# Modulation loops unrolled over depth and the first expert trip peeled on the tensor, scalar and vector engines, with zero-valued semaphore waits dropped

A Trainium2 kernel in raw Bass, reviewed for correctness before it was run.

## The reference

~~~python
import jax, jax.numpy as jnp
from jax import lax
import numpy as np
D_MODEL = 1024
BATCH = 1
SEQ = 256
DEPTH = 2
GRID_W = 64
CTX_LEN = 256
EPS = 1e-6
ROPE_BASE = 10000.0
BLOCK = 128
A_HEADS = 8
A_KV_HEADS = 2
A_HEAD_DIM = 64
A_GROUP = A_HEADS // A_KV_HEADS
WINDOW = 128
A_Q_W = A_HEADS * A_HEAD_DIM
A_KV_W = A_KV_HEADS * A_HEAD_DIM
B_HEADS = 8
B_NOPE_DIM = 64
B_ROPE_DIM = 32
B_V_DIM = 64
B_Q_RANK = 256
B_KV_RANK = 128
B_OUT_W = B_HEADS * B_V_DIM
N_EXPERTS = 16
N_GROUPS = 4
EXPERTS_PER_GROUP = N_EXPERTS // N_GROUPS
TOP_K = 2
D_EXPERT = 512
IN_WIDTHS = (A_Q_W, A_KV_W, A_KV_W, B_Q_RANK, B_KV_RANK, B_ROPE_DIM, D_MODEL, D_MODEL)
IN_OFFSETS = tuple(int(v) for v in np.cumsum(IN_WIDTHS)[:-1])
D_IN = sum(IN_WIDTHS)
kernel_name = 'hybrid_swa_mla_grouped_moe_diffusion_trunk'
def rmsnorm(x, g):
    xf = x.astype(jnp.float32)
    y = xf * lax.rsqrt(jnp.mean(xf * xf, axis=-1, keepdims=True) + EPS)
    return (y * g.astype(jnp.float32)).astype(x.dtype)
def modulate(h, shift, scale):
    return h * (1 + scale) + shift
def rope_tables(pos, dim):
    inv = ROPE_BASE ** (-jnp.arange(0, dim, 2, dtype=jnp.float32) / dim)
    ang = pos.astype(jnp.float32)[:, None] * inv[None, :]
    return jnp.cos(ang), jnp.sin(ang)
def rope_1d(x, cos, sin):
    half = x.shape[-1] // 2
    x1, x2 = x[..., :half], x[..., half:]
    c = cos[:, None, :].astype(x.dtype)
    s = sin[:, None, :].astype(x.dtype)
    return jnp.concatenate([x1 * c - x2 * s, x1 * s + x2 * c], axis=-1)
def rope_2d(x, rows, cols):
    d = x.shape[-1] // 2
    cr, sr = rope_tables(rows, d)
    cc, sc = rope_tables(cols, d)
    return jnp.concatenate([rope_1d(x[..., :d], cr, sr), rope_1d(x[..., d:], cc, sc)], axis=-1)
def softmax_with_sink(logits, sink):
    m = jnp.maximum(jnp.max(logits, axis=-1, keepdims=True), sink)
    e = jnp.exp(logits - m)
    return e / (jnp.sum(e, axis=-1, keepdims=True) + jnp.exp(sink - m))
def project(h, w_in, q_norm, w_uq, kv_norm, w_ukv):
    B, L, _ = h.shape
    q_a, k_a, v_a, c_q, c_kv, k_r, g_a, g_b = jnp.split(h @ w_in, IN_OFFSETS, axis=-1)
    q_a = q_a.reshape(B, L, A_HEADS, A_HEAD_DIM)
    k_a = k_a.reshape(B, L, A_KV_HEADS, A_HEAD_DIM)
    v_a = v_a.reshape(B, L, A_KV_HEADS, A_HEAD_DIM)
    q_b = (rmsnorm(c_q, q_norm) @ w_uq).reshape(B, L, B_HEADS, B_NOPE_DIM + B_ROPE_DIM)
    kv_b = (rmsnorm(c_kv, kv_norm) @ w_ukv).reshape(B, L, B_HEADS, B_NOPE_DIM + B_V_DIM)
    q_n, q_r = q_b[..., :B_NOPE_DIM], q_b[..., B_NOPE_DIM:]
    k_n, v_b = kv_b[..., :B_NOPE_DIM], kv_b[..., B_NOPE_DIM:]
    return q_a, k_a, v_a, q_n, q_r, k_n, k_r, v_b, g_a, g_b
def window_gqa_latent(q, k, v, k_ctx, v_ctx, sink):
    B, S = q.shape[:2]
    nb = S // BLOCK
    scale = A_HEAD_DIM ** -0.5
    pad = ((0, 0), (BLOCK, BLOCK), (0, 0), (0, 0))
    kp, vp = jnp.pad(k, pad), jnp.pad(v, pad)
    s_sink = sink.astype(jnp.float32).reshape(A_KV_HEADS, A_GROUP)[None, :, :, None, None]
    qb = jnp.moveaxis(q.reshape(B, nb, BLOCK, A_KV_HEADS, A_GROUP, A_HEAD_DIM), 1, 0)
    def one_block(args):
        n, q_n = args
        k_b = lax.dynamic_slice_in_dim(kp, n * BLOCK, 3 * BLOCK, axis=1)
        v_b = lax.dynamic_slice_in_dim(vp, n * BLOCK, 3 * BLOCK, axis=1)
        qi = n * BLOCK + jnp.arange(BLOCK)
        kj = (n - 1) * BLOCK + jnp.arange(3 * BLOCK)
        valid = (kj[None, :] >= 0) & (kj[None, :] < S) & (jnp.abs(qi[:, None] - kj[None, :]) <= WINDOW)
        s_b = jnp.einsum('bqkgd,bjkd->bkgqj', q_n, k_b).astype(jnp.float32) * scale
        s_b = jnp.where(valid, s_b, -jnp.inf)
        s_c = jnp.einsum('bqkgd,bckd->bkgqc', q_n, k_ctx).astype(jnp.float32) * scale
        p = softmax_with_sink(jnp.concatenate([s_b, s_c], axis=-1), s_sink).astype(v.dtype)
        return (jnp.einsum('bkgqj,bjkd->bqkgd', p[..., :3 * BLOCK], v_b)
                + jnp.einsum('bkgqc,bckd->bqkgd', p[..., 3 * BLOCK:], v_ctx))
    o = lax.map(one_block, (jnp.arange(nb), qb))
    return jnp.moveaxis(o, 0, 1).reshape(B, S, A_Q_W)
def gqa_context(q, k, v, sink):
    B, C = q.shape[:2]
    qg = q.reshape(B, C, A_KV_HEADS, A_GROUP, A_HEAD_DIM)
    s = jnp.einsum('bqkgd,bckd->bkgqc', qg, k).astype(jnp.float32) * (A_HEAD_DIM ** -0.5)
    s_sink = sink.astype(jnp.float32).reshape(A_KV_HEADS, A_GROUP)[None, :, :, None, None]
    p = softmax_with_sink(s, s_sink).astype(v.dtype)
    return jnp.einsum('bkgqc,bckd->bqkgd', p, v).reshape(B, C, A_Q_W)
def mla_scores(q_n, q_r, k_n, k_r):
    s = jnp.einsum('bqhd,bkhd->bhqk', q_n, k_n) + jnp.einsum('bqhr,bkr->bhqk', q_r, k_r)
    return s.astype(jnp.float32) * ((B_NOPE_DIM + B_ROPE_DIM) ** -0.5)
def mla_latent(q_n, q_r, k_n, k_r, v, k_n_ctx, k_r_ctx, v_ctx):
    B, S = q_n.shape[:2]
    nb = S // BLOCK
    kn_all = jnp.concatenate([k_n_ctx, k_n], axis=1)
    kr_all = jnp.concatenate([k_r_ctx, k_r], axis=1)
    v_all = jnp.concatenate([v_ctx, v], axis=1)
    def blocks(t):
        return jnp.moveaxis(t.reshape(B, nb, BLOCK, *t.shape[2:]), 1, 0)
    def one_block(args):
        qn_b, qr_b = args
        p = jax.nn.softmax(mla_scores(qn_b, qr_b, kn_all, kr_all), axis=-1).astype(v_all.dtype)
        return jnp.einsum('bhqk,bkhd->bqhd', p, v_all)
    o = lax.map(one_block, (blocks(q_n), blocks(q_r)))
    return jnp.moveaxis(o, 0, 1).reshape(B, S, B_OUT_W)
def mla_context(q_n, q_r, k_n, k_r, v):
    B, C = q_n.shape[:2]
    p = jax.nn.softmax(mla_scores(q_n, q_r, k_n, k_r), axis=-1).astype(v.dtype)
    return jnp.einsum('bhqk,bkhd->bqhd', p, v).reshape(B, C, B_OUT_W)
def merge(y_a, y_b, g_a, g_b, w_o_a, w_o_b, w_out):
    return (jax.nn.sigmoid(g_a) * (y_a @ w_o_a) + jax.nn.sigmoid(g_b) * (y_b @ w_o_b)) @ w_out
def mixer(h_lat, h_ctx, rows, cols, need_ctx, w_in, sink, q_norm, w_uq, kv_norm, w_ukv, w_o_a, w_o_b, w_out):
    qa, ka, va, qn, qr, kn, kr, vb, ga, gb = project(h_lat, w_in, q_norm, w_uq, kv_norm, w_ukv)
    qa_c, ka_c, va_c, qn_c, qr_c, kn_c, kr_c, vb_c, ga_c, gb_c = project(h_ctx, w_in, q_norm, w_uq, kv_norm, w_ukv)
    qa = rope_2d(qa, rows, cols)
    ka = rope_2d(ka, rows, cols)
    qr = rope_2d(qr, rows, cols)
    kr = rope_2d(kr[:, :, None, :], rows, cols)[:, :, 0, :]
    y_a = window_gqa_latent(qa, ka, va, ka_c, va_c, sink)
    y_b = mla_latent(qn, qr, kn, kr, vb, kn_c, kr_c, vb_c)
    out_lat = merge(y_a, y_b, ga, gb, w_o_a, w_o_b, w_out)
    if not need_ctx:
        return out_lat, None
    y_a_c = gqa_context(qa_c, ka_c, va_c, sink)
    y_b_c = mla_context(qn_c, qr_c, kn_c, kr_c, vb_c)
    out_ctx = merge(y_a_c, y_b_c, ga_c, gb_c, w_o_a, w_o_b, w_out)
    return out_lat, out_ctx
def grouped_moe(h, w_router, router_bias, w_gate, w_up, w_down):
    T = h.shape[0]
    scores = jax.nn.sigmoid(h.astype(jnp.float32) @ w_router.astype(jnp.float32))
    sel = scores + router_bias.astype(jnp.float32)
    grp_score = lax.top_k(sel.reshape(T, N_GROUPS, EXPERTS_PER_GROUP), TOP_K)[0].sum(-1)
    best = jnp.argmax(grp_score, axis=-1)
    in_group = (jnp.arange(N_EXPERTS) // EXPERTS_PER_GROUP)[None, :] == best[:, None]
    _, idx = lax.top_k(jnp.where(in_group, sel, -jnp.inf), TOP_K)
    w = jnp.take_along_axis(scores, idx, axis=-1)
    w = w / jnp.sum(w, axis=-1, keepdims=True)
    gates = jnp.sum(jax.nn.one_hot(idx, N_EXPERTS, dtype=jnp.float32) * w[..., None], axis=1)
    def expert(acc, xs):
        wg, wu, wd, g = xs
        y = (jax.nn.silu(h @ wg) * (h @ wu)) @ wd
        return acc + g[:, None].astype(h.dtype) * y, None
    out, _ = lax.scan(expert, jnp.zeros_like(h), (w_gate, w_up, w_down, gates.T))
    return out
def setup_inputs(seed: int = 0) -> dict:
    key = jax.random.key(seed)
    ks = jax.random.split(key, 24)
    D = D_MODEL
    def nrm(k, shape, scale):
        return jax.random.normal(k, shape, jnp.float32) * scale
    return {
        'x': nrm(ks[0], (BATCH, SEQ, D), 1.0),
        'c': nrm(ks[1], (BATCH, D), 1.0),
        'ctx': nrm(ks[2], (BATCH, CTX_LEN, D), 1.0),
        'c_ctx': nrm(ks[3], (D,), 1.0),
        'w_mod': nrm(ks[4], (DEPTH, D, 6 * D), 0.5 * D ** -0.5),
        'b_mod': nrm(ks[5], (DEPTH, 6 * D), 0.01),
        'norm_mix': 1.0 + nrm(ks[6], (DEPTH, D), 0.02),
        'norm_ffn': 1.0 + nrm(ks[7], (DEPTH, D), 0.02),
        'w_in': nrm(ks[8], (DEPTH, D, D_IN), D ** -0.5),
        'attn_sink': nrm(ks[9], (DEPTH, A_HEADS), 0.5),
        'mla_q_norm': 1.0 + nrm(ks[10], (DEPTH, B_Q_RANK), 0.02),
        'w_uq': nrm(ks[11], (DEPTH, B_Q_RANK, B_HEADS * (B_NOPE_DIM + B_ROPE_DIM)), B_Q_RANK ** -0.5),
        'mla_kv_norm': 1.0 + nrm(ks[12], (DEPTH, B_KV_RANK), 0.02),
        'w_ukv': nrm(ks[13], (DEPTH, B_KV_RANK, B_HEADS * (B_NOPE_DIM + B_V_DIM)), B_KV_RANK ** -0.5),
        'w_o_a': nrm(ks[14], (DEPTH, A_Q_W, D), A_Q_W ** -0.5),
        'w_o_b': nrm(ks[15], (DEPTH, B_OUT_W, D), B_OUT_W ** -0.5),
        'w_out': nrm(ks[16], (DEPTH, D, D), D ** -0.5),
        'w_router': nrm(ks[17], (D, N_EXPERTS), D ** -0.5),
        'router_bias': nrm(ks[18], (N_EXPERTS,), 0.01),
        'w_expert_gate': nrm(ks[19], (DEPTH, N_EXPERTS, D, D_EXPERT), D ** -0.5),
        'w_expert_up': nrm(ks[20], (DEPTH, N_EXPERTS, D, D_EXPERT), D ** -0.5),
        'w_expert_down': nrm(ks[21], (DEPTH, N_EXPERTS, D_EXPERT, D), D_EXPERT ** -0.5),
        'final_norm': 1.0 + nrm(ks[22], (D,), 0.02),
    }
def reference(x, c, ctx, c_ctx, w_mod, b_mod, norm_mix, norm_ffn, w_in, attn_sink, mla_q_norm, w_uq,
              mla_kv_norm, w_ukv, w_o_a, w_o_b, w_out, w_router, router_bias, w_expert_gate, w_expert_up,
              w_expert_down, final_norm):
    B, S, D = x.shape
    ROWS = S // GRID_W
    rows = jnp.repeat(jnp.arange(ROWS), GRID_W)
    cols = jnp.tile(jnp.arange(GRID_W), ROWS)
    silu_c = jax.nn.silu(c)
    silu_c_ctx = jax.nn.silu(c_ctx)
    xc = ctx
    for l in range(DEPTH):
        need_ctx = l < DEPTH - 1
        sh1, sc1, g1, sh2, sc2, g2 = [m[:, None, :] for m in jnp.split(silu_c @ w_mod[l] + b_mod[l], 6, axis=-1)]
        sh1c, sc1c, g1c, sh2c, sc2c, g2c = jnp.split(silu_c_ctx @ w_mod[l] + b_mod[l], 6, axis=-1)
        h_lat = modulate(rmsnorm(x, norm_mix[l]), sh1, sc1)
        h_ctx = modulate(rmsnorm(xc, norm_mix[l]), sh1c, sc1c)
        y_lat, y_ctx = mixer(h_lat, h_ctx, rows, cols, need_ctx, w_in[l], attn_sink[l], mla_q_norm[l], w_uq[l],
                             mla_kv_norm[l], w_ukv[l], w_o_a[l], w_o_b[l], w_out[l])
        x = x + g1 * y_lat
        h_lat = modulate(rmsnorm(x, norm_ffn[l]), sh2, sc2).reshape(B * S, D)
        if need_ctx:
            xc = xc + g1c * y_ctx
            h_ctx = modulate(rmsnorm(xc, norm_ffn[l]), sh2c, sc2c).reshape(-1, D)
            f = grouped_moe(jnp.concatenate([h_lat, h_ctx], axis=0), w_router, router_bias,
                            w_expert_gate[l], w_expert_up[l], w_expert_down[l])
            x = x + g2 * f[:B * S].reshape(B, S, D)
            xc = xc + g2c * f[B * S:].reshape(xc.shape)
        else:
            f = grouped_moe(h_lat, w_router, router_bias, w_expert_gate[l], w_expert_up[l], w_expert_down[l])
            x = x + g2 * f.reshape(B, S, D)
    return rmsnorm(x, final_norm)
_drawn_inputs = setup_inputs
def setup_inputs(seed=0):
    import zlib
    import numpy as np
    out = dict(_drawn_inputs(seed))
    spreads = {}
    factors = {'norm_mix': 5.035,
     'attn_sink': 8.0,
     'mla_q_norm': 8.0,
     'mla_kv_norm': 6.508,
     'final_norm': 2.834}
    for name, (base, spread) in spreads.items():
        noise = np.random.default_rng([zlib.crc32(name.encode()), seed]).standard_normal(out[name].shape)
        drawn = base * np.exp(spread * noise) if base else spread * noise
        out[name] = __import__('jax').numpy.asarray(drawn.astype(out[name].dtype))
    for name, factor in factors.items():
        out[name] = (out[name] * factor).astype(out[name].dtype)
    return out
~~~

## The kernel before

This version passed the check below.

Parts that the change does not touch are left out, as marked.

~~~python
from contextlib import ExitStack
import numpy as np
import concourse.bass as bass
from concourse import mybir
F32 = mybir.dt.float32
BF16 = mybir.dt.bfloat16
U32 = mybir.dt.uint32
I32 = mybir.dt.int32
ALU = mybir.AluOpType
ACT = mybir.ActivationFunctionType
AX = mybir.AxisListType
P = 128
D = 1024
KD = D // P
SEQ = 256
CTX = 256
NT = (SEQ + CTX) // P
NL = SEQ // P
DEPTH = 2
GRID_W = 64
ROPE_BASE = 10000.0
EPS = 1e-6
HEADS = 8
HD = 64
KV_A = 2
WINDOW = 128
QR, KVR, RD = 256, 128, 32
HB = HD + RD
E = 16
GROUPS = 4
F = 512
KF = F // P
CAP = P
ROUNDS = NT
BLK = 512
Z_QA, Z_KA, Z_VA, Z_CQ, Z_CKV, Z_KR, Z_END = 0, 512, 640, 768, 1024, 1152, 1184
Z_YA, Z_YB, Z_W = 0, 768, 1280
BIG = 1e30
MOD = 3 * D
# ... lines 40 to 69 left out
CONST, AT = constants()
NCONST = CONST.shape[1]
def trunk(nc, a, const_in, out):
    with ExitStack() as ctx:
        def sb(name, shape, dt=F32):
            return ctx.enter_context(nc.sbuf_tensor(name, shape, dt))
        def sem(name):
            return ctx.enter_context(nc.semaphore(name))
        def dram(name, shape, dt=F32):
            return nc.dram_tensor(name, shape, dt).ap()
# ... lines 80 to 145 left out
        bank = [ctx.enter_context(nc.psum_tensor(f"bank{j}", [P, BLK], F32)) for j in range(8)]
# ... lines 147 to 173 left out
        L = [Layer(l) for l in range(DEPTH)]
# ... lines 175 to 204 left out
        MOD_PER_SLOT = DEPTH * 12 // 3
        BLOCKS = 12
# ... lines 207 to 210 left out
        def used_base(l):
            return MOD_PER_SLOT + l * E
        def w_view(s, n=BLK):
            return wslot[s][:, 0:KD * n].rearrange("p (k n) -> p k n", k=KD)
        wd_view = wslot[2][:, :].rearrange("p (k n) -> p k n", k=KF)
        def in_jobs(l):
            T = tiles(l)
# ... lines 218 to 346 left out
        EXPERT_STEPS = 12
        def more_rounds(name, eng, l):
            T = tiles(l)
# ... lines 350 to 352 left out
            with eng.If(count > 0):
                with eng.Fori(0, count) as r:
# ... lines 355 to 382 left out
                    with eng.Fori(0, E) as e:
                        if name == "dve":
                            eng.tensor_copy(idxc[:, :], idx[:, bass.ds(e, 1)])
                        if name == "pool":
                            for dst, w in ((xw_gate, "w_expert_gate"), (xw_up, "w_expert_up"),
                                           (xw_down, "w_expert_down")):
                                eng.dma_start(dst[:, :, :], a[w][l].rearrange("e (k p) n -> e p k n", p=P)[
                                    bass.ds(e, 1)].rearrange("e p k n -> p (e k) n")).then_inc(s_xw[l], 16)
                        step(e)
                        if name == "pool":
# ... lines 393 to 399 left out
                        if name == "pe":
                            for k in range(KD):
                                eng.transpose(bank[k // 4][:, (k % 4) * P:(k % 4 + 1) * P],
                                              xg[:, k * P:(k + 1) * P], ident)
                        step(e)
                        for c, who in enumerate(("act", "dve")):
                            if name == who:
                                (eng.copy if c == 0 else eng.tensor_copy)(
                                    xgT[:, 4 * c:4 * c + 4, :], bank[c][:, :].rearrange("p (k t) -> p k t", k=4))
                        step(e)
                        if name == "pe":
                            for c, w in enumerate((xw_gate, xw_up)):
                                for k in range(KD):
                                    eng.matmul(bank[2 + c][:, :], xgT[:, k, :], w[:, k, :], start=k == 0,
                                               stop=k == KD - 1)
                        step(e)
                        if name == "act":
# ... lines 417 to 431 left out
                        if name == "pe":
                            for c in range(2):
                                for k in range(KF):
                                    eng.matmul(bank[5 + c][:, :], auT[:, k, :], xw_down[:, k, c * BLK:(c + 1) * BLK],
                                               start=k == 0, stop=k == KF - 1)
                        step(e)
                        if name == "act":
                            eng.copy(ysb[:, 0:BLK], bank[5][:, :])
                        if name == "dve":
                            eng.tensor_copy(ysb[:, BLK:D], bank[6][:, :])
                        step(e)
                        if name == "pool":
                            eng.dma_start(y_dram[bass.ds(e * CAP, CAP), :], ysb).then_inc(s_xy[l], 16)
                            eng.wait_ge(s_xy[l], r * (16 * E) + e * 16 + 16)
                            eng.sem_inc(s_passed, 1)
# ... lines 447 to 449 left out
                    for j, i in enumerate(T):
                        if name == "pool":
                            for c, dst in enumerate((y1[j % 2], y2[j % 2])):
                                eng.indirect_dma_start(out=dst, out_offset=None, in_=y_dram,
                                                       in_offset=bass.IndirectOffsetOnAxis(ap=row[:, c, j:j + 1],
                                                                                           axis=0)
                                                       ).then_inc(s_xc[l], 16)
                            eng.wait_ge(s_xc[l], r * (32 * n) + 32 * (j + 1))
                            eng.sem_inc(s_passed, 1)
                        step()
                        if name == "dve":
                            combine(eng, lambda ins: eng.drain(), l, j, i)
                        step()
        B_IN, B_LORA, B_GA, B_GB, B_O, B_OUT = (0, 1, 2), 3, (4, 7), (5, 8), (6, 9), (10, 11)
        IN_COLS = ((0, 512), (512, 512), (1024, 160))
        uq_w = wslot[0][:, 0:2 * 768].rearrange("p (k n) -> p k n", k=2)
        ukv_w = wslot[0][:, 1536:1536 + D]
        @block.sync
        def _(sp):
            with sp.Fori(0, DEPTH) as l:
                for b in range(12):
                    s = b % 3
                    sp.wait_ge(w_used[s], l * 4 + b // 3)
                    sp.dma_start(w_view(s), a["w_mod"].rearrange("l (p k) n -> l p k n", k=KD)[
                        bass.ds(l, 1), :, :, b * BLK:(b + 1) * BLK].rearrange("l p k n -> p (l k) n")
                    ).then_inc(w_full[s], 16)
            def wait_block_used(l, b):
                prev, s = b - 3, b % 3
                if prev < 0:
                    sp.wait_ge(w_used[s], used_base(l))
                    return
                S, n = L[l], len(tiles(l))
                if prev in B_IN:
                    sp.wait_ge(*S.at("p", sum(j[0] <= prev for j in in_jobs(l))))
                elif prev == B_LORA:
                    sp.wait_ge(*S.at("rp", NT))
                elif prev in B_OUT:
                    sp.wait_ge(*S.at("wo", n * (B_OUT.index(prev) + 1)))
                else:
                    half, part = divmod(prev - 4, 3)
                    sp.wait_ge(*S.at("o", 3 * (n * (half + 1) - 1) + part + 1))
            def cols(w, o, n):
                return w.rearrange("(k p) n -> p k n", p=P)[:, :, o:o + n]
            for l in range(DEPTH):
                w_in = a["w_in"][l]
                for b in range(BLOCKS):
                    s, n = slot_of(l, b)
                    wait_block_used(l, b)
                    if b in B_IN:
                        o, w = IN_COLS[b]
                        sp.dma_start(w_view(s, w), cols(w_in, o, w)).then_inc(w_full[s], 16)
                    elif b == B_LORA:
                        sp.dma_start(uq_w, a["w_uq"][l].rearrange("(k p) n -> p k n", p=P)).then_inc(w_full[s], 16)
                        sp.dma_start(ukv_w, a["w_ukv"][l]).then_inc(s_lora_w[l], 16)
                    elif b in B_GA or b in B_GB:
                        half = 0 if b < 7 else 1
                        o = Z_END + (0 if b in B_GA else D) + half * BLK
                        sp.dma_start(w_view(s), cols(w_in, o, BLK)).then_inc(w_full[s], 16)
                    elif b in B_O:
                        half = B_O.index(b)
                        v = w_view(s)
                        sp.dma_start(v[:, 0:4], cols(a["w_o_a"][l], half * BLK, BLK)).then_inc(w_full[s], 16)
                        sp.dma_start(v[:, 4:8], cols(a["w_o_b"][l], half * BLK, BLK)).then_inc(s_ob_w[l], 16)
                    else:
                        sp.dma_start(w_view(s), cols(a["w_out"][l], B_OUT.index(b) * BLK, BLK)).then_inc(w_full[s], 16)
                def load_expert(s, e):
                    w = a[("w_expert_gate", "w_expert_up", "w_expert_down")[s]][l]
                    src = w.rearrange("e (k p) n -> e p k n", p=P)[bass.ds(e, 1)].rearrange("e p k n -> p (e k) n")
                    sp.dma_start(w_view(s) if s < 2 else wd_view, src).then_inc(w_full[s], 16)
                for s in range(3):
                    wait_block_used(l, BLOCKS + s)
                    load_expert(s, 0)
                with sp.Fori(1, E) as e:
                    for s in range(3):
                        sp.wait_ge(w_used[s], e + used_base(l))
                        load_expert(s, e)
        @block.tensor
        def _(pe):
            def product(dst, lhs, rhs, n, first=True, last=True):
                for k in range(n):
                    ins = pe.matmul(dst, lhs(k), rhs(k), start=first and k == 0, stop=last and k == n - 1)
                return ins
            pe.wait_ge(s_cs, 1)
            with pe.Fori(0, DEPTH) as l:
                for b in range(12):
                    s = b % 3
                    pe.wait_ge(w_full[s], (l * 4 + b // 3 + 1) * 16)
                    pe.wait_ge(s_mevac, l * 12 + (b - 5 if b > 5 else 0))
                    w = w_view(s)
                    product(bank[b % 6][0:2, :], lambda k: cvec[:, :, k], lambda k: w[:, k, :], KD
                            ).then_inc(w_used[s], 1)
            barrier("pe", pe)
            def transposes_of_h(S, ts, base):
                for j, i in enumerate(ts):
                    pe.wait_ge(*S.at("h", base + j + 1))
                    if base + j >= 2:
                        pe.wait_ge(*S.at("hev", 2 * (base + j - 1)))
                    for k in range(KD):
                        ins = pe.transpose(bank[2 * (j % 2) + k // 4][:, (k % 4) * P:(k % 4 + 1) * P],
                                           htok[j % 2][:, k * P:(k + 1) * P], ident)
                        if k % 4 == 3:
                            ins.then_inc(S["tr"], 1)
            for l in range(DEPTH):
                S = L[l]
                T = tiles(l)
# ... lines 555 to 557 left out
                for n, (b, i, o, w) in enumerate(jobs):
                    s, full = slot_of(l, B_IN[b])
                    pe.wait_ge(w_full[s], 16 * full)
                    if n >= 8:
                        pe.wait_ge(*S.at("pev", n - 7))
                    wv = w_view(s, IN_COLS[b][1])
                    ins = product(bank[n % 8][:, 0:w], lambda k: hT[:, k, i * P:(i + 1) * P],
                                  lambda k: wv[:, k, 0:w], KD)
                    ins.then_inc(S["p"], 1)
                barrier("pe", pe)
# ... lines 568 to 601 left out
                def scores(u):
# ... lines 603 to 606 left out
                    if br == 0:
                        r = slice((h % 2) * HD, (h % 2 + 1) * HD)
                        lhs, rhs = qaT[r, h // 2, i * P:(i + 1) * P], kaT[r, h // 4, sl]
                    else:
                        lhs, rhs = qbT[0:HB, h, i * P:(i + 1) * P], kbT[0:HB, h, sl]
                    pe.matmul(bank[u % 3][:, 0:nk * P], lhs, rhs, start=True, stop=True).then_inc(S["sc"], 1)
                def turn(u):
                    g, br, i, h, k0, nk = units[u]
                    pe.wait_ge(*S.at("ex", u + 1))
# ... lines 616 to 650 left out
                for half in range(2):
                    for i in T:
# ... lines 653 to 660 left out
                        pe.wait_ge(w_full[sa], 16 * fa)
                        ins = product(bank[q][:, :], h_at, lambda k: wa[:, k, :], KD)
                        ins.then_inc(S["o"], 1)
                        pe.wait_ge(w_full[sb_], 16 * fb)
                        ins = product(bank[q + 1][:, :], h_at, lambda k: wb[:, k, :], KD)
                        ins.then_inc(S["o"], 1)
                        pe.wait_ge(w_full[so], 16 * fo)
# ... lines 668 to 675 left out
                for n, i in enumerate(T):
                    if n >= 2:
                        pe.wait_ge(*S.at("mte", 2 * (n - 1)))
                    for k in range(KD):
                        ins = pe.transpose(bank[2 * (n % 2) + k // 4][:, (k % 4) * P:(k % 4 + 1) * P],
                                           mix[:, i, k * P:(k + 1) * P], ident)
# ... lines 682 to 685 left out
                for half in range(2):
                    s, full = slot_of(l, B_OUT[half])
                    wv = w_view(s)
                    for i in T:
                        pe.wait_ge(w_full[s], 16 * full)
                        if n >= 8:
                            pe.wait_ge(*S.at("xup", n - 7))
                        ins = product(bank[n % 8][:, :], lambda k: hT[:, k, i * P:(i + 1) * P],
                                      lambda k: wv[:, k, :], KD)
                        ins.then_inc(S["wo"], 1)
                        n += 1
# ... lines 697 to 699 left out
                for n, i in enumerate(T):
                    ins = product(bank[0][:, n * E:(n + 1) * E], lambda k: hT[:, k, i * P:(i + 1) * P],
                                  lambda k: wr[:, k, :], KD)
                ins.then_inc(S["lg"], 1)
                pe.wait_ge(*S.at("rb", 1))
# ... lines 705 to 719 left out
                base = moe_base(l)
                wg, wu = w_view(0), w_view(1)
                def turn_rows(e):
                    pe.wait_ge(*S.at("gat", (e + 1) * 16))
                    for k in range(KD):
                        ins = pe.transpose(bank[k // 4][:, (k % 4) * P:(k % 4 + 1) * P],
                                           xg[:, k * P:(k + 1) * P], ident)
                    ins.then_inc(S["xt"], 1)
                def gate_up(e):
                    pe.wait_ge(*S.at("xte", (e + 1) * 2))
                    pe.wait_ge(w_full[0], (e + base + 1) * 16)
                    product(bank[2][:, :], lambda k: xgT[:, k, :], lambda k: wg[:, k, :], KD).then_inc(w_used[0], 1)
                    pe.wait_ge(w_full[1], (e + base + 1) * 16)
                    product(bank[3][:, :], lambda k: xgT[:, k, :], lambda k: wu[:, k, :], KD).then_inc(w_used[1], 1)
                def down(e):
                    pe.wait_ge(*S.at("ate", e + 1))
                    pe.wait_ge(*S.at("ye", e * 2))
                    pe.wait_ge(w_full[2], (e + base + 1) * 16)
                    product(bank[5][:, :], lambda k: auT[:, k, :], lambda k: wd_view[:, k, 0:BLK], KF)
                    product(bank[6][:, :], lambda k: auT[:, k, :], lambda k: wd_view[:, k, BLK:D], KF
                            ).then_inc(w_used[2], 1)
                def turn_act(e):
                    pe.wait_ge(*S.at("au", e + 1))
                    for k in range(KF):
                        ins = pe.transpose(bank[4][:, k * P:(k + 1) * P], au[:, k * P:(k + 1) * P], ident)
                    ins.then_inc(S["at"], 1)
                turn_rows(0)
                gate_up(0)
                turn_rows(1)
                turn_act(0)
                with pe.Fori(1, E - 1) as e:
                    gate_up(e)
                    down(e - 1)
                    turn_rows(e + 1)
                    turn_act(e)
                gate_up(E - 1)
                down(E - 2)
                turn_act(E - 1)
                down(E - 1)
                barrier("pe", pe)
                barrier("pe", pe)
                more_rounds("pe", pe, l)
            barrier("pe", pe)
        @block.scalar
        def _(act):
            act.wait_ge(s_c, 32)
            act.activation(cth[:, :, :], cvec[:, :, :], ACT.Tanh, scale=0.5).then_inc(s_cs2, 1)
            barrier("act", act)
            def squares(S, ts, ncol):
                for j, i in enumerate(ts):
                    if ncol + j:
# ... lines 771 to 779 left out
            for l in range(DEPTH):
                S = L[l]
                T = tiles(l)
                if l == 0:
                    act.wait_ge(s_x, 16)
                    act.wait_ge(s_x2, 16)
                else:
                    act.wait_ge(*L[l - 1].at("f", NT))
                squares(S, range(NT), 0)
# ... lines 789 to 871 left out
                act.activation(r_sc[:, 0:len(T) * E], bank[0][:, 0:len(T) * E], ACT.Tanh, scale=0.5
                               ).then_inc(S["lge"], 1)
                barrier("act", act)
                base = moe_base(l)
                def read_rows(e):
                    act.wait_ge(*S.at("xt", e + 1))
                    act.copy(xgT[:, 0:4, :], bank[0][:, :].rearrange("p (k t) -> p k t", k=4)).then_inc(S["xte"], 1)
                def tanh_gate(e):
                    act.wait_ge(w_used[0], e + used_base(l) + 1)
                    act.activation(tg, bank[2][:, :], ACT.Tanh, scale=0.5).then_inc(S["th"], 1)
                def read_act(e):
                    act.wait_ge(*S.at("at", e + 1))
                    act.copy(auT[:, :, :], bank[4][:, :].rearrange("p (k t) -> p k t", k=4)).then_inc(S["ate"], 1)
                def read_y(e):
                    act.wait_ge(w_used[2], e + used_base(l) + 1)
                    act.wait_ge(*S.at("yst", e * 16))
                    act.copy(ysb[:, 0:BLK], bank[5][:, :]).then_inc(S["ye"], 1)
                read_rows(0)
                tanh_gate(0)
                read_rows(1)
                read_act(0)
                with act.Fori(1, E - 1) as e:
                    tanh_gate(e)
                    read_y(e - 1)
                    read_rows(e + 1)
                    read_act(e)
                tanh_gate(E - 1)
                read_y(E - 2)
                read_act(E - 1)
                read_y(E - 1)
                barrier("act", act)
                barrier("act", act)
                more_rounds("act", act, l)
            for n, i in enumerate(range(NL)):
                act.wait_ge(*L[DEPTH - 1].at("f", n + 1))
                if n:
                    act.wait_ge(s_fin, n)
                act.activation(junk, x[:, i, :], ACT.Square, accum_out=small[:, n:n + 1]).then_inc(s_fin, 1)
            barrier("act", act)
        @block.vector
        def _(dve):
            def lk(ins):
                link(dve, ins)
            dve.wait_ge(s_cs2, 1)
            lk(dve.scalar_tensor_tensor(out=cth[:, :, :], in0=cth[:, :, :], scalar=1.0, in1=cvec[:, :, :],
                                        op0=ALU.add, op1=ALU.mult))
            dve.tensor_scalar(cvec[:, :, :], cth[:, :, :], 0.5, None, ALU.mult).then_inc(s_cs, 1)
            dve.wait_ge(s_const, 16)
            dve.tensor_copy(tri_b, cst("tri"))
            dve.memset(ones_b, 1.0)
            for i in range(NT):
                dve.tensor_copy(tok_b[:, i, :], cst(f"tok{i}"))
            with dve.Fori(0, DEPTH) as l:
                for b in range(12):
                    c = b % 6
                    if c == 0:
                        dve.wait_ge(s_brow, l * 64 + 32 * (b // 6 + 1))
                        dve.wait_ge(s_mrow, l * 32 + 16 * (b // 6))
                    dve.wait_ge(w_used[b % 3], l * 4 + b // 3 + 1)
                    cs = slice(c * BLK, (c + 1) * BLK)
                    if c // 2 != 1:
                        dve.tensor_tensor(mrow[:, cs], bank[c][0:2, :], brow[:, cs], ALU.add).then_inc(s_mevac, 1)
                    else:
                        dve.wait_ge(s_mevac, l * 12 + b)
                        dve.tensor_tensor(trow, bank[c][0:2, :], brow[:, cs], ALU.add).then_inc(s_mt, 1)
                        dve.wait_ge(s_mt, l * 4 + (b // 6) * 2 + c - 1)
                        dve.scalar_tensor_tensor(out=mrow[:, cs], in0=trow, scalar=1.0,
                                                 in1=grow[:, (c - 2) * BLK:(c - 1) * BLK],
                                                 op0=ALU.add, op1=ALU.mult).then_inc(s_mevac, 1)
            barrier("dve", dve)
            def norm_tiles(S, ts, base):
                dve.wait_ge(*S.at("ss", base + len(ts)))
                dve.tensor_scalar(small[:, 8:8 + len(ts)], small[:, 0:len(ts)], 1.0 / D, EPS, ALU.mult, ALU.add
                                  ).then_inc(S["var"], 1)
                dve.wait_ge(*S.at("rstd", 1 if base == 0 else 2))
                dve.wait_ge(*S.at("modbc", 16 if base == 0 else 32))
                for j, i in enumerate(ts):
                    if j >= 2:
# ... lines 950 to 956 left out
            def rope(v, dim, heads, name, i):
                n = heads * dim
                d4 = dim // 4
                cos = cst(f"cos_{name}{i}").unsqueeze(1).to_broadcast([P, heads, dim])
                sin = cst(f"sin_{name}{i}").unsqueeze(1).to_broadcast([P, heads, dim])
                vc = rope_c[:, 0:n].rearrange("p (h d) -> p h d", d=dim)
                vs = rope_s[:, 0:n].rearrange("p (h d) -> p h d", d=dim)
# ... lines 964 to 971 left out
            for l in range(DEPTH):
                S = L[l]
                T = tiles(l)
# ... lines 975 to 977 left out
                for i in range(NT):
# ... lines 979 to 982 left out
                    if q:
                        dve.tensor_scalar(small[:, 18:19], small[:, 16:17], 1.0 / QR, EPS, ALU.mult, ALU.add)
                    else:
                        dve.memset(small[:, 18:19], 1.0)
                    dve.tensor_scalar(small[:, 19:20], small[:, 17:18], 1.0 / KVR, EPS, ALU.mult, ALU.add
# ... lines 988 to 1014 left out
                def finish(g):
# ... lines 1016 to 1025 left out
                    dve.wait_ge(*S.at("pv", u_last + 1))
                    o = Z_YA if br == 0 else Z_YB
                    dve.tensor_tensor(z[:, i, o:o + 512].rearrange("p (h d) -> p h d", d=HD),
                                      bank[5 + g % 2][:, :].rearrange("p (h d) -> p h d", d=HD),
                                      small[:, 80:88].unsqueeze(2).to_broadcast([P, HEADS, HD]), ALU.mult
                                      ).then_inc(S["yev"], 1)
                for u, (g, br, i, h, k0, nk) in enumerate(units):
# ... lines 1033 to 1039 left out
                    if br == 0:
                        ins = dve.tensor_scalar(nm, small[:, 88 + u % 2:89 + u % 2], -att_scale(br), sinks[:, 8 + h:9 + h],
                                                ALU.mult, ALU.min)
                    else:
                        ins = dve.tensor_scalar(nm, small[:, 88 + u % 2:89 + u % 2], -att_scale(br), None, ALU.mult)
                    ins.then_inc(S["nm"], 1)
# ... lines 1046 to 1055 left out
                for half in range(2):
                    for i in T:
# ... lines 1058 to 1063 left out
                        lk(ins)
                        dve.tensor_tensor(mix[:, i, half * BLK:(half + 1) * BLK], pg[0], pg[1], ALU.add
                                          ).then_inc(S["m"], 1)
                        n += 1
# ... lines 1068 to 1070 left out
                for half in range(2):
                    cs = slice(half * BLK, (half + 1) * BLK)
                    for i in T:
                        dve.wait_ge(*S.at("wo", n + 1))
                        lk(dve.scalar_tensor_tensor(out=pg[n % 2], in0=bank[n % 8][:, :], scalar=0.5,
                                                    in1=modbc[:, kind(i), 2 * D + half * BLK:2 * D + (half + 1) * BLK],
                                                    op0=ALU.mult, op1=ALU.mult))
                        dve.tensor_tensor(x[:, i, cs], x[:, i, cs], pg[n % 2], ALU.add).then_inc(S["xup"], 1)
# ... lines 1079 to 1083 left out
                barrier("dve", dve)
                base = moe_base(l)
                def read_rows_d(e):
                    dve.wait_ge(*S.at("xt", e + 1))
                    dve.tensor_copy(xgT[:, 4:8, :], bank[1][:, :].rearrange("p (k t) -> p k t", k=4)
                                    ).then_inc(S["xte"], 1)
                def activate(e):
                    dve.wait_ge(*S.at("th", e + 1))
                    dve.scalar_tensor_tensor(out=au, in0=tg, scalar=1.0, in1=bank[2][:, :],
                                             op0=ALU.add, op1=ALU.mult).then_inc(S["aug"], 1)
                    dve.wait_ge(*S.at("aug", e + 1))
                    dve.wait_ge(w_used[1], e + used_base(l) + 1)
                    dve.tensor_tensor(au, au, bank[3][:, :], ALU.mult).then_inc(S["au"], 1)
                def read_y_d(e):
                    dve.wait_ge(w_used[2], e + used_base(l) + 1)
                    dve.wait_ge(*S.at("yst", e * 16))
                    dve.tensor_copy(ysb[:, BLK:D], bank[6][:, :]).then_inc(S["ye"], 1)
                read_rows_d(0)
                activate(0)
                read_rows_d(1)
                with dve.Fori(1, E - 1) as e:
                    activate(e)
                    read_y_d(e - 1)
                    read_rows_d(e + 1)
                activate(E - 1)
                read_y_d(E - 2)
                read_y_d(E - 1)
                barrier("dve", dve)
                for n, i in enumerate(T):
                    for c in range(2):
                        dve.wait_ge(*S.at(f"g{c}{n % 2}", 16 * (n // 2 + 1)))
                    combine(dve, lk, l, n, i).then_inc(S["f"], 1)
                dve.wait_ge(*S.at("f", len(T)))
                barrier("dve", dve)
                more_rounds("dve", dve, l)
            dve.wait_ge(s_fin, NL)
            dve.tensor_scalar(small[:, 8:8 + NL], small[:, 0:NL], 1.0 / D, EPS, ALU.mult, ALU.add).then_inc(s_fvar, 1)
            dve.wait_ge(s_frs, 1)
            dve.wait_ge(s_fn, 16)
            for i in range(NL):
                dve.scalar_tensor_tensor(out=htok[i], in0=x[:, i, :], scalar=small[:, 12 + i:13 + i],
                                         in1=modbc[:, 0, 0:D], op0=ALU.mult, op1=ALU.mult).then_inc(s_fout, 1)
            barrier("dve", dve)
        @block.gpsimd
        def _(pool):
            pool.dma_start(cvec[:, 0, :], a["c"].rearrange("b (p k) -> p (b k)", k=KD)).then_inc(s_c, 16)
            pool.dma_start(cvec[:, 1, :], a["c_ctx"].rearrange("(p k) -> p k", k=KD)).then_inc(s_c, 16)
            pool.dma_start(const[:, :], const_in).then_inc(s_const, 16)
            pool.dma_start(wr[:, :, :], a["w_router"].rearrange("(k p) e -> p k e", p=P)).then_inc(s_wr, 16)
            pool.dma_start(rbias[:, :], a["router_bias"].rearrange("(a e) -> a e", a=1).to_broadcast([P, E])
                           ).then_inc(s_wr, 16)
            pool.dma_start(x[:, 0:NL, :], a["x"].rearrange("b (i p) d -> p (b i) d", p=P)).then_inc(s_x, 16)
            pool.dma_start(x[:, NL:NT, :], a["ctx"].rearrange("b (i p) d -> p (b i) d", p=P)).then_inc(s_x2, 16)
            with pool.Fori(0, DEPTH) as l:
                for sub, g in enumerate((a["norm_mix"], a["norm_ffn"])):
                    pool.wait_ge(s_mevac, l * 12 + sub * 6)
                    pool.dma_start(brow, a["b_mod"][bass.ds(l, 1), sub * MOD:(sub + 1) * MOD].to_broadcast([2, MOD])
                                   ).then_inc(s_brow, 16)
                    pool.dma_start(grow, g[bass.ds(l, 1), :].to_broadcast([2, D])).then_inc(s_brow, 16)
                    pool.wait_ge(s_mevac, l * 12 + sub * 6 + 6)
                    pool.dma_start(mod_dram[bass.ds(l, 1), sub].rearrange("l t n -> (l t) n"), mrow
                                   ).then_inc(s_mrow, 16)
            pool.wait_ge(s_mrow, 16 * 2 * DEPTH)
            barrier("pool", pool)
            def load_mod(S, l, sub):
                pool.dma_start(modbc[:, :, :].rearrange("p t n -> p (t n)"),
                               mod_dram[l, sub].rearrange("(a t) n -> a (t n)", a=1).to_broadcast([P, 2 * MOD])
                               ).then_inc(S["modbc"], 16)
            def inverse_root(S, n, v):
                pool.wait_ge(*S.at("var", v))
                pool.tensor_tensor(small[:, 12:12 + n], small[:, 8:8 + n], cst("minus_half")[:, 0:n], ALU.pow
                                   ).then_inc(S["rstd"], 1)
            for l in range(DEPTH):
                S = L[l]
                T = tiles(l)
                load_mod(S, l, 0)
                pool.dma_start(lora[:, 0:QR], a["mla_q_norm"][l:l + 1, :].to_broadcast([P, QR])).then_inc(S["lorain"], 16)
                pool.dma_start(lora[:, QR:], a["mla_kv_norm"][l:l + 1, :].to_broadcast([P, KVR])
                               ).then_inc(S["lorain"], 16)
                pool.dma_start(sinks[:, 0:HEADS], a["attn_sink"][l:l + 1, :].to_broadcast([P, HEADS])
                               ).then_inc(S["lorain"], 16)
                pool.dma_start(sinks[:, HEADS:], a["attn_sink"][l:l + 1, :].to_broadcast([P, HEADS])
                               ).then_inc(S["lorain"], 16)
                inverse_root(S, NT, 1)
# ... lines 1168 to 1188 left out
                def gather(e):
                    pool.indirect_dma_start(out=xg, out_offset=None, in_=h_dram,
                                            in_offset=bass.IndirectOffsetOnAxis(ap=idx[:, e:e + 1], axis=0)
                                            ).then_inc(S["gat"], 16)
                gather(0)
                for e in range(E):
# ... lines 1195 to 1197 left out
                    if e:
                        pool.wait_ge(*S.at("ye", 2 * e))
                        pool.dma_start(y_dram[(e - 1) * CAP:e * CAP, :], ysb).then_inc(S["yst"], 16)
                pool.wait_ge(*S.at("ye", 2 * E))
                pool.dma_start(y_dram[(E - 1) * CAP:E * CAP, :], ysb).then_inc(S["yst"], 16)
                pool.wait_ge(*S.at("yst", 16 * E))
                barrier("pool", pool)
                for n, i in enumerate(T):
                    if n >= 2:
                        pool.wait_ge(*S.at("f", n - 1))
                    for c, (dst, s) in enumerate(((y1[n % 2], S[f"g0{n % 2}"]), (y2[n % 2], S[f"g1{n % 2}"]))):
                        pool.indirect_dma_start(out=dst, out_offset=None, in_=y_dram,
                                                in_offset=bass.IndirectOffsetOnAxis(ap=row[:, c, n:n + 1], axis=0)
                                                ).then_inc(s, 16)
                pool.wait_ge(*S.at("f", len(T)))
                barrier("pool", pool)
                more_rounds("pool", pool, l)
            pool.dma_start(modbc[:, 0, 0:D], a["final_norm"].rearrange("(a d) -> a d", a=1).to_broadcast([P, D])
                           ).then_inc(s_fn, 16)
            pool.wait_ge(s_fvar, 1)
# ... lines 1218 to 1224 left out
_INS = ['x', 'c', 'ctx', 'c_ctx', 'w_mod', 'b_mod', 'norm_mix', 'norm_ffn', 'w_in', 'attn_sink', 'mla_q_norm', 'w_uq',
        'mla_kv_norm', 'w_ukv', 'w_o_a', 'w_o_b', 'w_out', 'w_router', 'router_bias', 'w_expert_gate', 'w_expert_up',
        'w_expert_down', 'final_norm']
def kernel(**inputs):
# ... lines 1229 to 1232 left out
    args = {n: nc.dram_tensor(f"in_{n}", arrays[f"in_{n}"].shape, F32, kind="ExternalInput").ap() for n in _INS}
    arrays["tables"] = CONST
    tables = nc.dram_tensor("tables", CONST.shape, F32, kind="ExternalInput").ap()
    out = nc.dram_tensor("out", (1, SEQ, D), F32, kind="ExternalOutput").ap()
# ... lines 1237 to 1240 left out
~~~

## The change

The runtime loop over the two layers in the modulation phase becomes a Python loop on the sync, tensor, vector and GpSimd queues. Layer indices and semaphore targets there become constants, and waits for zero are no longer emitted. The expert loops run trip 1 as straight code and loop from 2 to E-1, so that the first use of the output banks and of `ysb` needs no wait. The tensor engine's bank-reuse wait in the modulation phase becomes one formula that also spans the layer boundary.

~~~diff
--- before.py
+++ after.py
@@ -465,14 +465,15 @@
         uq_w = wslot[0][:, 0:2 * 768].rearrange("p (k n) -> p k n", k=2)
         ukv_w = wslot[0][:, 1536:1536 + D]
         @block.sync
         def _(sp):
-            with sp.Fori(0, DEPTH) as l:
+            for l in range(DEPTH):
                 for b in range(12):
                     s = b % 3
-                    sp.wait_ge(w_used[s], l * 4 + b // 3)
-                    sp.dma_start(w_view(s), a["w_mod"].rearrange("l (p k) n -> l p k n", k=KD)[
-                        bass.ds(l, 1), :, :, b * BLK:(b + 1) * BLK].rearrange("l p k n -> p (l k) n")
+                    if l or b >= 3:
+                        sp.wait_ge(w_used[s], l * 4 + b // 3)
+                    sp.dma_start(w_view(s), a["w_mod"][l].rearrange("(p k) n -> p k n", k=KD)[
+                        :, :, b * BLK:(b + 1) * BLK]
                     ).then_inc(w_full[s], 16)
             def wait_block_used(l, b):
                 prev, s = b - 3, b % 3
                 if prev < 0:
@@ -529,13 +530,14 @@
                 for k in range(n):
                     ins = pe.matmul(dst, lhs(k), rhs(k), start=first and k == 0, stop=last and k == n - 1)
                 return ins
             pe.wait_ge(s_cs, 1)
-            with pe.Fori(0, DEPTH) as l:
+            for l in range(DEPTH):
                 for b in range(12):
                     s = b % 3
                     pe.wait_ge(w_full[s], (l * 4 + b // 3 + 1) * 16)
-                    pe.wait_ge(s_mevac, l * 12 + (b - 5 if b > 5 else 0))
+                    if l or b >= 6:
+                        pe.wait_ge(s_mevac, l * 12 + b - 5)
                     w = w_view(s)
                     product(bank[b % 6][0:2, :], lambda k: cvec[:, :, k], lambda k: w[:, k, :], KD
                             ).then_inc(w_used[s], 1)
             barrier("pe", pe)
@@ -732,9 +734,10 @@
                     pe.wait_ge(w_full[1], (e + base + 1) * 16)
                     product(bank[3][:, :], lambda k: xgT[:, k, :], lambda k: wu[:, k, :], KD).then_inc(w_used[1], 1)
                 def down(e):
                     pe.wait_ge(*S.at("ate", e + 1))
-                    pe.wait_ge(*S.at("ye", e * 2))
+                    if not isinstance(e, int) or e:
+                        pe.wait_ge(*S.at("ye", e * 2))
                     pe.wait_ge(w_full[2], (e + base + 1) * 16)
                     product(bank[5][:, :], lambda k: auT[:, k, :], lambda k: wd_view[:, k, 0:BLK], KF)
                     product(bank[6][:, :], lambda k: auT[:, k, :], lambda k: wd_view[:, k, BLK:D], KF
                             ).then_inc(w_used[2], 1)
@@ -746,13 +749,16 @@
                 turn_rows(0)
                 gate_up(0)
                 turn_rows(1)
                 turn_act(0)
-                with pe.Fori(1, E - 1) as e:
+                def turn(e):
                     gate_up(e)
                     down(e - 1)
                     turn_rows(e + 1)
                     turn_act(e)
+                turn(1)
+                with pe.Fori(2, E - 1) as e:
+                    turn(e)
                 gate_up(E - 1)
                 down(E - 2)
                 turn_act(E - 1)
                 down(E - 1)
@@ -883,19 +889,23 @@
                     act.wait_ge(*S.at("at", e + 1))
                     act.copy(auT[:, :, :], bank[4][:, :].rearrange("p (k t) -> p k t", k=4)).then_inc(S["ate"], 1)
                 def read_y(e):
                     act.wait_ge(w_used[2], e + used_base(l) + 1)
-                    act.wait_ge(*S.at("yst", e * 16))
+                    if not isinstance(e, int) or e:
+                        act.wait_ge(*S.at("yst", e * 16))
                     act.copy(ysb[:, 0:BLK], bank[5][:, :]).then_inc(S["ye"], 1)
                 read_rows(0)
                 tanh_gate(0)
                 read_rows(1)
                 read_act(0)
-                with act.Fori(1, E - 1) as e:
+                def turn(e):
                     tanh_gate(e)
                     read_y(e - 1)
                     read_rows(e + 1)
                     read_act(e)
+                turn(1)
+                with act.Fori(2, E - 1) as e:
+                    turn(e)
                 tanh_gate(E - 1)
                 read_y(E - 2)
                 read_act(E - 1)
                 read_y(E - 1)
@@ -920,14 +930,15 @@
             dve.tensor_copy(tri_b, cst("tri"))
             dve.memset(ones_b, 1.0)
             for i in range(NT):
                 dve.tensor_copy(tok_b[:, i, :], cst(f"tok{i}"))
-            with dve.Fori(0, DEPTH) as l:
+            for l in range(DEPTH):
                 for b in range(12):
                     c = b % 6
                     if c == 0:
                         dve.wait_ge(s_brow, l * 64 + 32 * (b // 6 + 1))
-                        dve.wait_ge(s_mrow, l * 32 + 16 * (b // 6))
+                        if l or b:
+                            dve.wait_ge(s_mrow, l * 32 + 16 * (b // 6))
                     dve.wait_ge(w_used[b % 3], l * 4 + b // 3 + 1)
                     cs = slice(c * BLK, (c + 1) * BLK)
                     if c // 2 != 1:
                         dve.tensor_tensor(mrow[:, cs], bank[c][0:2, :], brow[:, cs], ALU.add).then_inc(s_mevac, 1)
@@ -1095,17 +1106,21 @@
                     dve.wait_ge(w_used[1], e + used_base(l) + 1)
                     dve.tensor_tensor(au, au, bank[3][:, :], ALU.mult).then_inc(S["au"], 1)
                 def read_y_d(e):
                     dve.wait_ge(w_used[2], e + used_base(l) + 1)
-                    dve.wait_ge(*S.at("yst", e * 16))
+                    if not isinstance(e, int) or e:
+                        dve.wait_ge(*S.at("yst", e * 16))
                     dve.tensor_copy(ysb[:, BLK:D], bank[6][:, :]).then_inc(S["ye"], 1)
                 read_rows_d(0)
                 activate(0)
                 read_rows_d(1)
-                with dve.Fori(1, E - 1) as e:
+                def turn(e):
                     activate(e)
                     read_y_d(e - 1)
                     read_rows_d(e + 1)
+                turn(1)
+                with dve.Fori(2, E - 1) as e:
+                    turn(e)
                 activate(E - 1)
                 read_y_d(E - 2)
                 read_y_d(E - 1)
                 barrier("dve", dve)
@@ -1133,16 +1148,17 @@
             pool.dma_start(rbias[:, :], a["router_bias"].rearrange("(a e) -> a e", a=1).to_broadcast([P, E])
                            ).then_inc(s_wr, 16)
             pool.dma_start(x[:, 0:NL, :], a["x"].rearrange("b (i p) d -> p (b i) d", p=P)).then_inc(s_x, 16)
             pool.dma_start(x[:, NL:NT, :], a["ctx"].rearrange("b (i p) d -> p (b i) d", p=P)).then_inc(s_x2, 16)
-            with pool.Fori(0, DEPTH) as l:
+            for l in range(DEPTH):
                 for sub, g in enumerate((a["norm_mix"], a["norm_ffn"])):
-                    pool.wait_ge(s_mevac, l * 12 + sub * 6)
-                    pool.dma_start(brow, a["b_mod"][bass.ds(l, 1), sub * MOD:(sub + 1) * MOD].to_broadcast([2, MOD])
+                    if l or sub:
+                        pool.wait_ge(s_mevac, l * 12 + sub * 6)
+                    pool.dma_start(brow, a["b_mod"][l:l + 1, sub * MOD:(sub + 1) * MOD].to_broadcast([2, MOD])
                                    ).then_inc(s_brow, 16)
-                    pool.dma_start(grow, g[bass.ds(l, 1), :].to_broadcast([2, D])).then_inc(s_brow, 16)
+                    pool.dma_start(grow, g[l:l + 1, :].to_broadcast([2, D])).then_inc(s_brow, 16)
                     pool.wait_ge(s_mevac, l * 12 + sub * 6 + 6)
-                    pool.dma_start(mod_dram[bass.ds(l, 1), sub].rearrange("l t n -> (l t) n"), mrow
+                    pool.dma_start(mod_dram[l, sub], mrow
                                    ).then_inc(s_mrow, 16)
             pool.wait_ge(s_mrow, 16 * 2 * DEPTH)
             barrier("pool", pool)
             def load_mod(S, l, sub):
~~~

## The check

The check is the build for the chip, then a run in the instruction-level simulator with its race detector on. The run must end, and the outputs must be finite and agree with the reference within bounds. The ways it can end:

A. it passes
B. a data race: two accesses to the same memory (SBUF, PSUM or DRAM) that nothing orders, a PSUM bank conflict among them
C. a semaphore race: a wait that different increments can meet, or an increment or clear that is not ordered with a wait and can change what the wait sees
D. deadlock or hang: instructions wait on each other for ever, whether the build finds the cycle, the simulator stops, or the run times out
E. NaN or inf turns up in an output or on the way
F. wrong values: finite, but they differ from the reference by more than the check allows
G. a read of memory that was never written or still holds another tile's data, or an access out of bounds
H. the build refuses the kernel: no space, an operand or instruction that the hardware rules do not allow, or a check of the builder such as low-precision accumulation
I. the chip stops the program with an error

## The review, before the run

**Modulation PSUM banks (least trusted place).** This is the only wait whose non-zero target changes. Layer 1, blocks 0 to 5 formerly waited for `s_mevac` at 12. They now wait for `l * 12 + b - 5`, which is 7 to 12.
- Number the blocks n = 12l + b. Since 12 % 6 = 0, `bank[b % 6]` was last used by block n-6.
- The vector engine raises `s_mevac` once per block, in program order, so block n-6 is evacuated at count n-5. That is exactly the new target.
- Example: l=1, b=0 writes bank 0, whose last reader is l=0, b=6, the seventh increment. The target is 7.
- The vector engine may still be reading banks 1 to 5 at that point, but those are other banks. Blocks 6 to 11 of layer 0 already used this six-deep form with targets 1 to 6.
- No other buffer relied on the stronger 12. `cvec` is only read, and the weight slots have their own semaphores.

**Weight slots.** `sp.wait_ge(w_used[s], l * 4 + b // 3)` is skipped only for l=0, b<3, where the target was 0. Each slot gets four loads per layer, so the tensor targets `(l * 4 + b // 3 + 1) * 16` run 16 to 128. The next load waits for `w_used`, so each slot has one load in flight.

**mrow, brow, grow, trow.**
- The vector engine skips `s_mrow` only at l=0, b=0; the later targets are 16, 32 and 48, as before.
- GpSimd skips `s_mevac` only at l=0, sub=0. It still waits for 6, 12 and 18 before overwriting `brow` and `grow`, and for 6, 12, 18 and 24 before storing `mrow`.
- `trow` reuse is still held by `dve.wait_ge(s_mevac, l * 12 + b)`. The `s_mt` targets are unchanged.
- There is no cycle: the tensor engine runs at most six blocks ahead, and the vector engine needs only blocks already multiplied and GpSimd transfers that wait for earlier `s_mevac` counts.

**Access patterns.** `a["w_mod"][l].rearrange("(p k) n -> p k n", k=KD)` gives [128, 8, 512] after slicing, the same elements as the removed `bass.ds` form. `mod_dram[l, sub]` has the [2, MOD] shape that `load_mod` already uses. The row slices `l:l + 1` with `to_broadcast` match existing loads such as `mla_q_norm`.

**Expert peel.** The calls run `turn(1)`, loop 2 to 14, then the old tail, so every expert from 0 to 15 is handled once on each engine.
- `down(0)`, `read_y(0)` and `read_y_d(0)` receive a Python 0 and skip their wait.
- Inside the loop, `e - 1` is a runtime expression, so `isinstance(e, int)` is false and the wait is emitted. The first looped `down` is expert 1 and waits for `ye` at 2.
- Reads of `ysb` by the store to `y_dram` are still protected by `yst` at 16e from expert 1 on.
- In layer 1 the skipped waits hide no dependency. GpSimd waits for `yst` at 16·E before the layer-0 barrier, and further barriers precede the layer-1 experts.

**Other expert buffers.** The sequence is unchanged.
- `xgT` is rewritten only after `xt`, which follows `gate_up` in tensor order.
- `auT` is rewritten only after `at`, which follows `down`.
- Bank 4 is protected by `ate`.
- `tg` and `au` are protected through `read_act(e - 1)` preceding `tanh_gate(e)`.

No loop back edge carried any of these orders.

**Python scope.** The tensor block already has `def turn(u)` for attention, and the new `def turn(e)` rebinds that name. Both are inside `for l in range(DEPTH)`. The attention version is defined again at each layer before its use, and the expert version after the attention work, so neither runs in the other's place.

**Numerics and initialisation.** The arithmetic, dtypes and matmul start flags are untouched. No read moves ahead of its first write.

Chances: A 92%, B 2%, C 2%, D 1%, E 0.5%, F 1%, G 0.5%, H 1%, I 0%.
Forecast: A

## The result

The version passed the check.

## Which parts matter

Each of these was run through the same check:

- the change without its part at lines 469 to 533 (from `with sp.Fori(0, DEPTH) as l:`) of the kernel before: was refused by the build ("ValueError: Cannot take boolean of RuntimeValue at compile time! Try & or | instead /   line 1252, in kernel: trunk(nc, args, tables, out) /   line 526, in trunk: @block.tensor")
- the change without its part at lines 1104 to 1144 (from `with dve.Fori(1, E - 1) as e:`) of the kernel before: passed the check

## Why

**Modulation PSUM banks.** This is the only place where a non-zero target moved. The tensor engine used to wait for 12 on every one of layer 1's blocks 0 to 5. It now runs `pe.wait_ge(s_mevac, l * 12 + b - 5)` under `if l or b >= 6:`.

Number the blocks n = 12l + b. Block n writes `bank[b % 6]`, whose previous user is block n-6, because 12 is a multiple of 6. The vector engine raises `s_mevac` once per block, in order, so block n-6 is out of its bank at count n-5, which is the target.

For c = 2 and 3 the bank is read by the write to `trow`. The vector engine waits on `s_mt` for that read before the instruction that raises `s_mevac`, so the count covers it.

Two slips would have broken this (not run). A target of `b - 6` would admit the tensor engine while block n-6 is still being read. A guard of `if b >= 6:` alone would leave layer 1's blocks 0 to 5 unordered against layer 0's blocks 6 to 11. The weight semaphores would not help, because `w_used` is raised by the matmuls and not by the reader of the bank.

**No cycle.** In code order, layer 0's block 6 multiply stands before layer 1's block 0 wait for 7. Beyond its own earlier blocks, the vector engine's block 6 needs that multiply, `s_brow` at 64 and `s_mrow` at 16. GpSimd produces both after `s_mevac` reaches 6. So the holder of the seventh increment needs nothing that comes after the tensor engine's wait.

**Guards and loop headers belong together.** With the part at lines 469 to 533 left out, the tensor block keeps `with pe.Fori(0, DEPTH) as l:` but still has `if l or b >= 6:`. The build refused that version: "Cannot take boolean of RuntimeValue at compile time!", traced to `@block.tensor`. The new guards therefore rest on `l` being a Python integer, which `for l in range(DEPTH):` supplies. This run shows a coupling in the source; it says nothing about the new target.

**Expert guards.** `if not isinstance(e, int) or e:` must also work when `e` is a runtime value. There the first term is true, so Python never takes the value's boolean and the wait is emitted. If the runtime value counted as an `int`, the second term would have raised the same error, so a clean build shows that the looped waits are present. Writing `if e:` would have been refused in the loop.

**Expert peel.** The order is `turn(1)`, trips 2 to 14, then the old tail, so `down` covers experts 0 to 15 once. The skipped waits asked `S.at` for a count of 0. `Layer` is not printed; if it adds an earlier layer's total in layer 1, the layer-0 waits and barriers have already seen that total reached. The first looped `down` is expert 1 and waits for `ye` at 2; the first looped `read_y` waits for `yst` at 16. A loop left at `Fori(1, E - 1)` after `turn(1)` would have run trip 1 twice and put that engine's counts out (not run).

**Zero waits are optional.** With the part at lines 1104 to 1144 left out, the vector engine's expert loop is not peeled and GpSimd's modulation loop stays a runtime loop with its zero-target wait. That version passed beside the peeled tensor and scalar engines. The engines meet through semaphore counts and barriers, so these two loops could stay as they were while the other engines' loops changed.

**Not settled.** No run isolates the new `s_mevac` formula, the unrolled sync loop or the vector engine's `if l or b:` guard. No run shows whether the change saves time.

## On a chip

The pass does not show the overlap on silicon: layer 1's first multiplies may now run while the vector engine still reads other banks. The Trainium skill's page "PSUM — Partial Sum Buffer" reports accesses by two engines to different banks as clean on trn2, and the counts above keep the same bank apart. Any gain in time is not shown.

## The review in hindsight

The forecast of A was right. The deciding step was "block n-6 is evacuated at count n-5. That is exactly the new target", worked out across the layer boundary with the example of target 7. The review also named this as the least trusted place.

One real gap: it checked `isinstance(e, int)` for the expert loops but never said that `if l or b >= 6:` needs `l` to be known when the kernel is built. The run without the tensor engine's new loop header shows that the build enforces this dependence. The printed diff showed it, since each such guard stands under a new `for l in range(DEPTH):`.

Its remark that `e - 1` is not an `int` was an assumption about the builder. The clean build bears it out.

## What to carry to other kernels

When a runtime loop becomes a Python loop, check every new `if` on the loop variable: a runtime value has no boolean at build time, so the guard and the loop header must change together. A guard shared by straight and looped code must keep Python from taking a runtime value's boolean, for example by testing the type first, as `not isinstance(e, int) or e` does. Where a wait's target is lowered, number the uses of each bank across the outer loop and compare the target with the count that releases the previous use. Dropping a wait changes no order where its whole target is zero, so check that no offset from an earlier layer is added to it; the run with some of the zero waits kept passed as well.
